# A change to a kernel

A Trainium2 kernel in Tile. Each change is traced through the code before it is run; then its result is given, and at the end why.

## The inputs

From the reference program:

~~~python
D_MODEL = 1024
BATCH = 1
SEQ = 256
DEPTH = 2
HEAD_DIM = 128
HEADS_PER_GROUP = 4
ATT_GROUPS = ((128, 1), (512, 4), (2048, 16))
N_GROUPS = len(ATT_GROUPS)
ATT_WIDTH = N_GROUPS * HEADS_PER_GROUP * HEAD_DIM
ATT_OUT = HEADS_PER_GROUP * HEAD_DIM
ROPE_DIM = HEAD_DIM // 4
ROPE_THETA = 500000.0
NEG_INF = -1e30
HYENA_WIDTH = D_MODEL
HYENA_ORDER = 2
SHORT_CONV = 3
FILTER_EMB = 33
FILTER_HIDDEN = 64
FILTER_INIT_SCALE = 0.05
DECAY_TARGET = 1e-2
FAST_DECAY_PCT = 0.3
SLOW_DECAY_PCT = 1.5
IN_WIDTH = 3 * ATT_WIDTH + 3 * HYENA_WIDTH
N_BRANCH = 2
D_FF = ((8 * D_MODEL // 3 + 255) // 256) * 256
RMS_EPS = 1e-6
kernel_name = "hybrid_dilated_attn_hyena_block"
_drawn_inputs = setup_inputs
def setup_inputs(seed: int = 0) -> dict:
    key = jax.random.key(seed)
    ks = jax.random.split(key, 24)
    def nrm(k, shape, scale):
        return jax.random.normal(k, shape, jnp.float32) * scale
    def gain(k):
        return 1.0 + nrm(k, (DEPTH, D_MODEL), 0.05)
    return {
        "x": nrm(ks[0], (BATCH, SEQ, D_MODEL), 1.0),
        "norm_mix_pre": gain(ks[1]),
        "norm_mix_post": gain(ks[2]),
        "norm_ffn_pre": gain(ks[3]),
        "norm_ffn_post": gain(ks[4]),
        "w_in": nrm(ks[5], (DEPTH, D_MODEL, IN_WIDTH), D_MODEL ** -0.5),
        "conv_w": nrm(ks[6], (DEPTH, SHORT_CONV, 3 * HYENA_WIDTH), SHORT_CONV ** -0.5),
        "conv_b": nrm(ks[7], (DEPTH, 3 * HYENA_WIDTH), 0.02),
        "filt_w1": nrm(ks[8], (DEPTH, FILTER_EMB, FILTER_HIDDEN), FILTER_EMB ** -0.5),
        "filt_b1": nrm(ks[9], (DEPTH, FILTER_HIDDEN), 0.02),
        "filt_freq1": 1.0 + nrm(ks[10], (DEPTH, FILTER_HIDDEN), 0.1),
        "filt_w2": nrm(ks[11], (DEPTH, FILTER_HIDDEN, FILTER_HIDDEN), FILTER_HIDDEN ** -0.5),
        "filt_b2": nrm(ks[12], (DEPTH, FILTER_HIDDEN), 0.02),
        "filt_freq2": 1.0 + nrm(ks[13], (DEPTH, FILTER_HIDDEN), 0.1),
        "filt_w3": nrm(ks[14], (DEPTH, FILTER_HIDDEN, 2 * HYENA_ORDER * HYENA_WIDTH),
                       FILTER_HIDDEN ** -0.5 * FILTER_INIT_SCALE),
        "hyena_bias": nrm(ks[15], (DEPTH, HYENA_ORDER, HYENA_WIDTH), 1.0),
        "w_o_attn": nrm(ks[16], (DEPTH, ATT_OUT, D_MODEL), ATT_OUT ** -0.5),
        "w_o_hyena": nrm(ks[17], (DEPTH, HYENA_WIDTH, D_MODEL), HYENA_WIDTH ** -0.5),
        "w_gate": nrm(ks[18], (DEPTH, D_MODEL, N_BRANCH * D_MODEL), D_MODEL ** -0.5),
        "b_gate": nrm(ks[19], (DEPTH, N_BRANCH * D_MODEL), 0.02),
        "w_out": nrm(ks[20], (DEPTH, D_MODEL, D_MODEL), D_MODEL ** -0.5),
        "w_gate_up": nrm(ks[21], (DEPTH, D_MODEL, 2 * D_FF), D_MODEL ** -0.5),
        "w_down": nrm(ks[22], (DEPTH, D_FF, D_MODEL), D_FF ** -0.5),
    }
def setup_inputs(seed=0):
    import zlib
    import numpy as np
    out = dict(_drawn_inputs(seed))
    spreads = {}
    factors = {'filt_b1': 6.18, 'filt_b2': 6.686, 'filt_freq2': 2.792, 'b_gate': 5.531}
    for name, (base, spread) in spreads.items():
        noise = np.random.default_rng([zlib.crc32(name.encode()), seed]).standard_normal(out[name].shape)
        drawn = base * np.exp(spread * noise) if base else spread * noise
        out[name] = __import__('jax').numpy.asarray(drawn.astype(out[name].dtype))
    for name, factor in factors.items():
        out[name] = (out[name] * factor).astype(out[name].dtype)
    return out
~~~

## The kernel

This version passes the check below.

~~~python
import math
import numpy as np
import concourse.bass as bass
from concourse import mybir
from concourse.masks import make_identity
F32 = mybir.dt.float32
F32R = mybir.dt.float32r
BF16 = mybir.dt.bfloat16
AF = mybir.ActivationFunctionType
OP = mybir.AluOpType
PSUM = bass.MemoryType.PSUM
P = 128
D = 1024
L = 256
DEPTH = 2
KT = D // P
D_FF = 2816
NF = D_FF // P
SCALE = 128 ** -0.5
EPS = 1e-6
MAGIC = 1.5 * 2.0 ** 23
POOL_LO = 5
PC_H, PC_G, PC_OH, PC_OA, PC_OUT, PC_GU, PC_DN = 0, 24, 40, 48, 52, 60, 98
N_PIECES = 120
def trunk(tc, nc, a, out):
    import contextlib
    from collections import deque
    es = contextlib.ExitStack()
    with es:
        es.enter_context(tc.manual_schedule(engines={mybir.EngineType.PE}))
        pool = lambda name, bufs=1, **kw: es.enter_context(tc.tile_pool(name=name, bufs=bufs, **kw))
        cst = pool("cst")
        wp = pool("wp")
        big = pool("big")
        sm = pool("sm")
        ps = pool("ps", space=PSUM)
        def acc():
            return ps.tile([P, 512], F32, tag="ps", bufs=8, name="acc")
        def bigt(dt=F32, name="big"):
            return big.tile([P, 1024], dt, tag="big", bufs=22, name=name)
        def t512(name):
            return sm.tile([P, 512], F32, tag="t512", bufs=7, name=name)
        def r512(name):
            return sm.tile([P, 512], F32R, tag="r512", bufs=8, name=name)
        def f256(name, dt=F32):
            return sm.tile([P, L], dt, tag="f256", bufs=4, name=name)
        def s1(name):
            return sm.tile([P, 1], F32, tag="s1", bufs=12, name=name)
        def mm(o, lT, r, start, stop):
            nc.tensor.matmul(o, lT, r, start=start, stop=stop)
        def mm3(o, lh, ll, rh, rl, start, stop):
            mm(o, lh, rh, start, False)
            mm(o, lh, rl, False, False)
            mm(o, ll, rh, False, stop)
        def hi_of(o, i):
            return nc.scalar.activation(o, i, AF.Copy)
        def lo_of(o, i, h, eng=None):
            (eng or nc.vector).tensor_tensor(o, i, h, op=OP.subtract)
        vtt = nc.vector.tensor_tensor
        ptt = nc.gpsimd.tensor_tensor
        stt = nc.vector.scalar_tensor_tensor
        active, queue = [], deque()
        def tick(most=2):
            while queue and len(active) < most:
                active.append(queue.popleft())
            for g in list(active):
                if next(g, "end") == "end":
                    active.remove(g)
        def drain():
            while active or queue:
                tick()
        TAIL = 6
        LAST = 4
        START = 8
        AHEAD = 3
        RAW = 4
        def order():
            for l in range(DEPTH):
                for p in range(24):
                    yield a["wq"][l, p], 768
                for p in range(PC_H, PC_OH):
                    yield a["wa"][l, p], 1024
                for p in range(24, 48):
                    yield a["wq"][l, p], 768
                for p in range(PC_OH, PC_GU):
                    yield a["wa"][l, p], 1024
                for p in range(8):
                    yield a["wg"][l, p], 768
                for p in range(PC_GU, N_PIECES):
                    yield a["wa"][l, p], 1024
        source = order()
        loaded, halfway, ready = deque(), deque(), deque()
        shared = [True]
        count = [0, 0]
        def load(spare=False):
            nxt = next(source, None)
            if nxt:
                raw = bigt(name="raw") if spare else wp.tile([P, 1024], F32, tag="raw", bufs=RAW, name="raw")
                nc.sync.dma_start(raw[:, :nxt[1]], nxt[0])
                loaded.append((raw, nxt[1]))
        def split_hi():
            if not loaded:
                load()
            if loaded:
                raw, n = loaded.popleft()
                own = count[0] < 4
                if own:
                    h = wp.tile([P, 1024], F32R, tag="hi", bufs=4, name="whi")
                    lo = wp.tile([P, 1024], F32R, tag="lo", bufs=4, name="wlo")
                    count[0] += 1
                else:
                    h, lo = bigt(F32R, name="whi"), bigt(F32R, name="wlo")
                hi_of(h[:, :n], raw[:, :n])
                halfway.append((raw, n, h, lo, own))
        def split_lo(eng=None):
            if halfway:
                raw, n, h, lo, own = halfway.popleft()
                count[1] += 1
                share = shared[0] and count[1] % POOL_LO == 0 or count[1] == 6
                lo_of(lo[:, :n], raw[:, :n], h[:, :n], nc.gpsimd if share else eng)
                ready.append((h, lo, own))
        def prefetch():
            split_hi()
            split_lo()
        def piece(more=True):
            while more and len(ready) < AHEAD:
                n = len(ready)
                prefetch()
                if len(ready) == n:
                    break
            return ready.popleft()
        def done(pc):
            count[0] -= pc[2]
        X = [cst.tile([P, D], F32, name=f"X{i}") for i in range(2)]
        grow = bigt(name="grow")[0:1]
        nc.sync.dma_start(grow, a["gains"][0, 0:1])
        for s in (slice(0, 512), slice(512, 1024)):
            nc.sync.dma_start(X[0][:, s], a["x"][0:P, s])
        ones = cst.tile([1, P], F32, name="ones")
        nc.vector.memset(ones, 1.0)
        ident = cst.tile([P, P], F32, name="ident")
        make_identity(nc, ident)
        mh = cst.tile([P, 1], F32, name="mh")
        nc.vector.memset(mh, -0.5)
        rope = cst.tile([P, 2, 2, 48], F32, name="rope")
        mask = cst.tile([P, 2, 512], BF16, name="mask")
        cw = cst.tile([P, DEPTH, 24, 4], F32, name="cw")
        bgt = cst.tile([P, DEPTH, 16], F32, name="bgt")
        fpar = cst.tile([P, DEPTH, 4], F32, name="fpar")
        fc = bigt(name="fc")
        zT = fc[0:33, 0:256]
        fw1 = fc[0:33, 256:384].rearrange("p (l a) -> p l a", l=DEPTH)
        fw2 = fc[0:64, 384:640].rearrange("p (l a) -> p l a", l=DEPTH)
        dft_h = cst.tile([P, 4, P], F32R, name="dft_h")
        dft_l = cst.tile([P, 4, P], F32R, name="dft_l")
        inv = cst.tile([P, 4, P], F32, name="inv")
        gst = [cst.tile([P, 2, P], F32R, name=f"gst{l}") for l in range(DEPTH)]
        def load_filter_consts():
            nc.sync.dma_start(zT, a["zT"])
            nc.sync.dma_start(fw1, a["fw1"])
            nc.sync.dma_start(fw2, a["fw2"])
            nc.sync.dma_start(fpar, a["fpar"])
            nc.sync.dma_start(bgt, a["bg"])
        def load_consts():
            nc.sync.dma_start(cw, a["cw"])
            nc.sync.dma_start(inv, a["dft"][:, 512:1024].rearrange("p (a b) -> p a b", a=4))
            t = t512("dftraw")
            nc.sync.dma_start(t, a["dft"][:, 0:512])
            hv, lv = (x[:, :, :].rearrange("p a b -> p (a b)") for x in (dft_h, dft_l))
            hi_of(hv, t)
            lo_of(lv, t, hv)
            nc.sync.dma_start(rope, a["rope"])
            t = bigt(name="mask32")
            nc.sync.dma_start(t, a["mask"].rearrange("p a b -> p (a b)"))
            hi_of(mask[:, :, :].rearrange("p a b -> p (a b)"), t)
        def sine(o, pre, n, par, c0):
            arg = f256("arg")[:n]
            nc.vector.tensor_scalar(arg, pre, par[:n, c0:c0 + 1], par[:n, c0 + 1:c0 + 2], op0=OP.add, op1=OP.mult)
            k = f256("kk")[:n]
            nc.vector.tensor_scalar(k, arg, 1.0 / (2 * math.pi), MAGIC, op0=OP.mult, op1=OP.add)
            nc.vector.tensor_scalar(k, k, MAGIC, None, op0=OP.subtract)
            c1 = 6.28125
            c2 = math.floor((2 * math.pi - c1) * 2 ** 21) / 2 ** 21
            c3 = 2 * math.pi - c1 - c2
            for c in (c1, c2, c3):
                stt(arg, k, -c, arg, op0=OP.mult, op1=OP.add)
            nc.vector.tensor_scalar(arg, arg, math.pi, -math.pi, op0=OP.min, op1=OP.max)
            nc.scalar.activation(o, arg, AF.Sin)
        def filter_mlp(l):
            p1 = acc()
            mm(p1[:64, :L], fw1[:, l, :], zT, True, True)
            h1 = f256("h1")[:64]
            sine(h1, p1[:64, :L], 64, fpar[:, l, :], 0)
            yield
            yield
            yield
            yield
            p2 = acc()
            mm(p2[:, :L], fw2[:, l, :], h1, True, True)
            g = f256("g")
            sine(g, p2[:, :L], P, fpar[:, l, :], 2)
            gh = f256("gh", F32R)
            hi_of(gh, g)
            gv = gst[l][:, :, :].rearrange("p a b -> p (a b)")
            hi_of(gv[0:64], g[0:64])
            lo_of(gv[64:128], g[64:128], gh[64:128])
            yield
            yield
        def new_filter(l):
            K = [[[None, None], [None, None]] for v in range(2)]
            fd = bigt(F32R, name="fd")
            def consts():
                t = t512("dftraw")
                nc.sync.dma_start(t, a["dft"][:, 1024:1536])
                hi_of(fd[:, 0:512], t)
                lo_of(fd[:, 512:1024], t, fd[:, 0:512])
                return
                yield
            sh = {}
            return K, [consts()] + [filter_chunk(l, v, cc, K, fd, sh) for cc in range(4) for v in range(2)]
        def filter_chunk(l, v, cc, K, fd, shared):
            w = t512("w3")
            nc.sync.dma_start(w, a["w3"][l, v, cc])
            if v == 0:
                dec = sm.tile([P, 2, 256], F32, tag="dec", bufs=2, name="dec")
                nc.sync.dma_start(dec, a["dec"][cc])
                shared[cc] = dec
            dec = shared[cc]
            bb = sm.tile([P, 256], F32, tag="bb", bufs=1, name="bb")
            nc.sync.dma_start(bb, a["hyb"][l, v, cc * 256:(cc + 1) * 256].partition_broadcast(P))
            if cc % 2 == 0:
                for j in range(2):
                    K[v][j][cc // 2] = bigt(name=f"K{v}{j}{cc // 2}")
            sd = t512("sd")
            h = ptt(sd[:, 0:256], w[:, 0:256], w[:, 256:512], op=OP.add)
            late = l == 1 and cc == 2
            if late and v == 0:
                tc.keep_in_program_order(h)
            ptt(sd[:, 256:512], w[:, 0:256], w[:, 256:512], op=OP.subtract)
            sh, sl = r512("sh"), r512("sl")
            h = hi_of(sh, sd)
            if l == 0 and cc == 0:
                tc.keep_in_program_order(h)
            lo_of(sl, sd, sh, nc.gpsimd)
            for _ in range(4 if late else 2):
                yield
            Dh, Dl = [], []
            for e in range(2):
                h = acc()
                mm(h, gst[l][:, e, :], sh, True, False)
                mm(h, gst[l][:, e, :], sl, False, True)
                d = t512("dd")
                for q in range(2):
                    vtt(d[:, q * 256:(q + 1) * 256], h[:, q * 256:(q + 1) * 256], dec[:, e, :], op=OP.mult)
                dh, dl = r512("dh"), r512("dl")
                hi_of(dh, d)
                lo_of(dl, d, dh)
                Dh.append(dh)
                Dl.append(dl)
            yield
            yield
            hh, cq = cc // 2, cc % 2
            for s in range(2):
                z = acc()
                for e in range(2):
                    b = (2 * s + e) * P
                    mm3(z[:, e * 256:(e + 1) * 256], fd[:, b:b + P], fd[:, 512 + b:512 + b + P],
                        Dh[e][:, s * 256:(s + 1) * 256], Dl[e][:, s * 256:(s + 1) * 256], True, True)
                ev = f256("ev")
                if s == 0:
                    vtt(ev, z[:, 0:256], bb, op=OP.add)
                else:
                    nc.scalar.activation(ev, z[:, 0:256], AF.Copy)
                k0 = K[v][0][hh][:, cq * 512 + s * 256: cq * 512 + s * 256 + 256]
                k1 = K[v][1][hh][:, cq * 512 + s * 256: cq * 512 + s * 256 + 256]
                vtt(k0, z[:, 256:512], ev, op=OP.add)
                if s == 0:
                    vtt(k1, ev, z[:, 256:512], op=OP.subtract)
                else:
                    vtt(k1, z[:, 256:512], ev, op=OP.subtract)
            yield
        def gain(l, n):
            g = bigt(name="gain")
            nc.sync.dma_start(g, a["gains"][l, n].partition_broadcast(P))
            return g
        def square_sum(ss, h, half):
            jk = sm.tile([P, 512], BF16, tag="f256", bufs=4, name="jk")
            nc.scalar.activation(jk, half, AF.Square, scale=D ** -0.5, accum_out=ss[:, h:h + 1])
        def new_sums():
            return sm.tile([P, 2], F32, tag="s2", bufs=4, name="ss")
        def rstd_of(ss):
            v, r = s1("nv"), s1("nr")
            nc.gpsimd.tensor_scalar(v, ss[:, 0:1], ss[:, 1:2], EPS, op0=OP.add, op1=OP.add)
            ptt(r, v, mh, op=OP.pow)
            return r
        HALF = [slice(0, 512), slice(512, 1024)]
        def times_gain(bank, g, h):
            t = t512("pn")
            vtt(t, bank, g[:, HALF[h]], op=OP.mult)
            return t
        def add_to_x(i, t, r):
            for h in range(2):
                stt(X[i][:, HALF[h]], t[h], r, X[i][:, HALF[h]], op0=OP.mult, op1=OP.add)
        def x_rstd(i):
            ss = new_sums()
            for h in range(2):
                square_sum(ss, h, X[i][:, HALF[h]])
            return rstd_of(ss)
        def pre_b(i, r, g):
            u = bigt(name="u")
            for s in HALF:
                gs = g[s.start // 512] if isinstance(g, list) else g[:, s]
                stt(u[:, s], X[i][:, s], r, gs, op0=OP.mult, op1=OP.mult)
            return u
        def ordered():
            return tc.manual_schedule(engines={mybir.EngineType.Activation, mybir.EngineType.DVE,
                                               mybir.EngineType.Pool})
        def to_cols(i, u, U):
            for h in range(2):
                t = acc()
                for q in range(4):
                    nc.tensor.transpose(t[:, q * P:(q + 1) * P], u[:, h * 512 + q * P: h * 512 + (q + 1) * P], ident)
                uh, ul = (x[:, i * 512:(i + 1) * 512] for x in U[h])
                hi_of(uh, t)
                lo_of(ul, t, uh)
        def new_U():
            return [(bigt(F32R, name="UH"), bigt(F32R, name="UL")) for h in range(2)]
        def u_cols(U, k, i=None):
            vs = [x[:, :].rearrange("p (i k n) -> p i k n", i=2, k=4) for x in U[k // 4]]
            return [v[:, :, k % 4, :] if i is None else v[:, i, k % 4, :] for v in vs]
        def col_proj(U):
            pc = piece()
            wh, wl = pc[:2]
            o = acc()[:, :L]
            for k in range(KT):
                s = slice(k * P, (k + 1) * P)
                mm3(o, wh[:, s], wl[:, s], *u_cols(U, k), k == 0, k == KT - 1)
            done(pc)
            return o
        def rows_of(U, o, i, pc, kk, n):
            for k in range(2):
                kt = 2 * kk + k
                w = slice(k * n, (k + 1) * n)
                mm3(o[:, :n], *u_cols(U, kt, i), pc[0][:, w], pc[1][:, w], kt == 0, kt == KT - 1)
        def row_proj(l, n, left, gn, nxt):
            banks = [[acc() for h in range(2)] for i in range(2)]
            g = g2 = None
            def part(k, i, pc, lr, hs=(0, 1)):
                for h in hs:
                    mm3(banks[i][h], lr[0][:, i * P:(i + 1) * P], lr[1][:, i * P:(i + 1) * P],
                        pc[0][:, HALF[h]], pc[1][:, HALF[h]], k == 0, k == n - 1)
            held = []
            tail = TAIL if nxt else LAST
            for k in range(n):
                shared[0] = k < n - tail - 2
                pc, lr = piece(), left(k)
                part(k, 0, pc, lr)
                if k < n - tail:
                    part(k, 1, pc, lr)
                    done(pc)
                    tick()
                else:
                    held.append((k, pc, lr))
                if k == n - 2:
                    g, g2 = gain(l, gn), gain(*nxt) if nxt else None
            with ordered():
                ss = new_sums()
                for h in range(2):
                    square_sum(ss, h, banks[0][h])
                r = rstd_of(ss)
                if nxt:
                    split_hi()
                    for q in range(RAW + 1):
                        load(q >= RAW)
                add_to_x(0, [times_gain(banks[0][h], g, h) for h in range(2)], r)
                if nxt:
                    r = x_rstd(0)
                    split_lo()
                    u0 = pre_b(0, r, g2)
                else:
                    nc.sync.dma_start(out[0:P, :], X[0])
                ss, t, U = new_sums(), [], None
                for h in range(2):
                    for k, pc, lr in held:
                        if nxt and h and k == n - 2:
                            U = new_U()
                            to_cols(0, u0, U)
                        part(k, 1, pc, lr, (h,))
                    square_sum(ss, h, banks[1][h])
                    t.append(times_gain(banks[1][h], g, h))
                for _, pc, _ in held:
                    done(pc)
                r = rstd_of(ss)
                if not nxt:
                    add_to_x(1, t, r)
                    for s in HALF:
                        nc.sync.dma_start(out[P:2 * P, s], X[1][:, s])
                    return None, None
                def second():
                    split_hi()
                    split_lo(nc.gpsimd)
                    split_hi()
                    add_to_x(1, t, r)
                    split_lo()
                    ss2 = new_sums()
                    for h in range(2):
                        square_sum(ss2, h, X[1][:, HALF[h]])
                    split_hi()
                    r2 = rstd_of(ss2)
                    split_lo()
                    return pre_b(1, r2, g2)
                S = start(U, second)
                shared[0] = True
                return U, S
        def start(U, second, at=0):
            o = [[acc() for i in range(2)] for j in range(2)]
            pcs = []
            u1 = None
            for n in range(START):
                pcs.append(piece(not ready))
                rows_of(U, o[n // 4][0], 0, pcs[n], n % 4, 384)
                if n == at:
                    u1 = second()
                elif n == START - 3:
                    prefetch()
                    to_cols(1, u1, U)
                if len(ready) < 2 and n < START - 1:
                    prefetch()
            for n in range(START):
                rows_of(U, o[n // 4][1], 1, pcs[n], n % 4, 384)
                done(pcs[n])
                if len(ready) < 3:
                    prefetch()
            return o
        def ct(T, c, n=1):
            return T[c // 4][:, (c % 4) * L:(c % 4 + n) * L]
        def fold(z):
            f = z.rearrange("p c (r a) -> p c r a", r=4)[:, :, :, 0:32]
            b = z[:, :, ::-1].rearrange("p c (r a) -> p c r a", r=4)[:, :, :, 0:32]
            return f, b
        def conv(v, cc, z, xg, K):
            f, b = fold(z)
            eo = sm.tile([P, 2, 2, P], F32, tag="t512", bufs=7, name="eo")
            ptt(eo[:, 0].rearrange("p c (r a) -> p c r a", r=4), f, b, op=OP.add)
            ptt(eo[:, 1].rearrange("p c (r a) -> p c r a", r=4), f, b, op=OP.subtract)
            yield
            yield
            t = acc()
            for q in range(4):
                nc.tensor.transpose(t[:, q * P:(q + 1) * P], eo[:, q // 2, q % 2, :], ident)
            nh, nl = r512("nh"), r512("nl")
            hi_of(nh, t)
            lo_of(nl, t, nh)
            yield
            yield
            Y = []
            for j in range(2):
                zz = acc()
                for s in range(2):
                    mm3(zz[:, s * 256:(s + 1) * 256], dft_h[:, 2 * s + j, :], dft_l[:, 2 * s + j, :],
                        nh[:, s * 256:(s + 1) * 256], nl[:, s * 256:(s + 1) * 256], True, True)
                Kt = K[v][j][cc // 2][:, (cc % 2) * 512:(cc % 2) * 512 + 512]
                t1, t2 = t512("t1"), t512("t2")
                vtt(t1, zz, Kt, op=OP.mult)
                vtt(t2[:, 0:256], zz[:, 0:256], Kt[:, 256:512], op=OP.mult)
                vtt(t2[:, 256:512], zz[:, 256:512], Kt[:, 0:256], op=OP.mult)
                ptt(t1[:, 0:256], t1[:, 0:256], t1[:, 256:512], op=OP.subtract)
                ptt(t1[:, 256:512], t2[:, 0:256], t2[:, 256:512], op=OP.add)
                Y.append(t1)
            yield
            yield
            pq = acc()
            for c in range(2):
                for s in range(2):
                    w = slice(s * 256 + c * P, s * 256 + (c + 1) * P)
                    for j in range(2):
                        mm(pq[:, w], Y[j][:, w], inv[:, 2 * s + j, :], j == 0, j == 1)
            pe = f256("pe")
            nc.scalar.activation(pe, pq[:, 0:256], AF.Copy)
            ys = t512("ys")
            vtt(ys[:, 0:256], pq[:, 256:512], pe, op=OP.add)
            vtt(ys[:, 256:512], pe, pq[:, 256:512], op=OP.subtract)
            f, b = fold(xg)
            for q, w in enumerate((f, b)):
                ptt(w, w, ys[:, q * 256:(q + 1) * 256].rearrange("p (c r a) -> p c r a", c=2, r=4), op=OP.mult)
            yield
            yield
        def shortconv(l, y, u, c):
            w = [cw[:, l, c, q:q + 1] for q in range(4)]
            nc.scalar.activation(y, u, AF.Identity, bias=w[3], scale=w[1])
            stt(y[:, 64:256], u[:, 0:192], w[0], y[:, 64:256], op0=OP.mult, op1=OP.add)
            stt(y[:, 0:192], u[:, 64:256], w[2], y[:, 0:192], op0=OP.mult, op1=OP.add)
            stt(y[:, 1:64], u[:, 192:255], w[0], y[:, 1:64], op0=OP.mult, op1=OP.add)
            stt(y[:, 192:255], u[:, 1:64], w[2], y[:, 192:255], op0=OP.mult, op1=OP.add)
        def rotary(xq, i):
            xq = xq.rearrange("p (h d) -> p h d", d=P)
            x1, x2 = xq[:, :, 0:16], xq[:, :, 16:32]
            cs, sn = (rope[:, i, q, :].rearrange("p (h d) -> p h d", d=16) for q in range(2))
            rt = sm.tile([P, 4, 48], F32, tag="rt", bufs=2, name="rt")
            v4 = [rt[:, q, :].rearrange("p (h d) -> p h d", d=16) for q in range(4)]
            ptt(v4[0], x1, cs, op=OP.mult)
            ptt(v4[1], x2, sn, op=OP.mult)
            ptt(v4[2], x2, cs, op=OP.mult)
            ptt(v4[3], x1, sn, op=OP.mult)
            ptt(x1, v4[0], v4[1], op=OP.subtract)
            ptt(x2, v4[2], v4[3], op=OP.add)
        def attend(s, qk, vt, OT):
            GG = [bigt(name="G") for _ in range(2)]
            G = [GG[0][:, 0:512], GG[0][:, 512:1024], GG[1][:, 0:512]]
            for g in range(3):
                t = acc()
                for q in range(4):
                    j, i = q // 2, q % 2
                    nc.tensor.transpose(t[:, q * P:(q + 1) * P], qk[i][:, j * 384 + g * P: j * 384 + (g + 1) * P],
                                        ident)
                if g < 2:
                    nc.scalar.activation(G[g], t, AF.Copy)
                else:
                    nc.vector.tensor_copy(G[g], t)
                if g:
                    yield
            S = bigt(name="S")
            for i in range(2):
                sp = acc()
                mm(sp[:, 0:256], G[0][:, i * P:(i + 1) * P], G[0][:, 256:512], True, True)
                for g in (1, 2):
                    mm(sp[:, P + g * P:2 * P + g * P], G[g][:, i * P:(i + 1) * P],
                       G[g][:, 256 + i * P:256 + (i + 1) * P], True, True)
                Si = S[:, HALF[i]]
                mx, nm, den, rd = s1("mx"), s1("nm"), s1("den"), s1("rd")
                nc.vector.tensor_tensor_reduce(out=Si, in0=sp, in1=mask[:, i, :], scale=1.0, scalar=-3.0e38,
                                               op0=OP.add, op1=OP.max, accum_out=mx)
                nc.gpsimd.tensor_scalar(nm, mx, -SCALE, None, op0=OP.mult)
                nc.scalar.activation(Si, Si, AF.Exp, bias=nm, scale=SCALE, accum_out=den)
                nc.vector.reciprocal(rd, den)
                nc.vector.tensor_scalar(Si, Si, rd, None, op0=OP.mult)
            yield
            yield
            yield
            PT = bigt(name="PT")
            for i in range(2):
                t = acc()
                for q in range(4):
                    nc.tensor.transpose(t[:, q * P:(q + 1) * P], S[:, i * 512 + q * P:i * 512 + (q + 1) * P], ident)
                if i:
                    nc.scalar.activation(PT[:, HALF[i]], t, AF.Copy)
                else:
                    nc.vector.tensor_copy(PT[:, HALF[i]], t)
            yield
            op = acc()
            for i in range(2):
                for b in range(4):
                    kt = b if b < 2 else i
                    g = 0 if b < 2 else b - 1
                    w = slice(kt * 384 + g * P, kt * 384 + (g + 1) * P)
                    mm(op[:, i * P:(i + 1) * P], vt[:, w], PT[:, i * 512 + b * P:i * 512 + (b + 1) * P], b == 0, b == 3)
            w = slice(s * L, (s + 1) * L)
            hi_of(OT[0][:, w], op[:, :L])
            lo_of(OT[1][:, w], op[:, :L], OT[0][:, w])
            yield
        def qkv_out(j, i, o, qk, vt):
            if j < 2:
                w = slice(j * 384, (j + 1) * 384)
                nc.scalar.activation(qk[i][:, w], o[:, :384], AF.Copy)
                rotary(qk[i][:, w], i)
            else:
                nc.scalar.activation(vt[:, i * 384:(i + 1) * 384], o[:, :384], AF.Copy)
        def mixer(l, U, o, K):
            qk = [bigt(name="qk") for i in range(2)]
            for j in range(2):
                for i in range(2):
                    qkv_out(j, i, o[j][i], qk, None)
            OT = bigt(F32R, name="OTH"), bigt(F32R, name="OTL")
            def slot(s, qk, then=None):
                vt = bigt(name="vt")
                for j in range(3) if s else (2,):
                    if j == 2 and then:
                        while convs[0]:
                            tick()
                        then()
                    o = [acc() for i in range(2)]
                    for kk in range(4):
                        pc = piece()
                        for i in range(2):
                            rows_of(U, o[i], i, pc, kk, 384)
                        done(pc)
                        if kk < 3:
                            tick()
                    for i in range(2):
                        qkv_out(j, i, o[i], qk, vt)
                    tick()
                return attend(s, qk, vt, OT)
            queue.append(slot(0, qk))
            queue.append(slot(1, [bigt(name="qk") for i in range(2)]))
            convs = [4]
            X1 = [bigt(name="X1") for h in range(2)]
            X2 = [bigt(name="X2") for h in range(2)]
            for cc in range(4):
                hv = t512("hv")
                for T, c0 in ((None, 0), (X1, 8), (X2, 16)):
                    for q in range(2):
                        c = 2 * cc + q
                        shortconv(l, ct(T, c) if T else hv[:, q * L:(q + 1) * L], col_proj(U), c0 + c)
                        tick()
                x1c, x2c = (ct(T, 2 * cc, 2).rearrange("p (c n) -> p c n", c=2) for T in (X1, X2))
                hvc = hv[:, :].rearrange("p (c n) -> p c n", c=2)
                def both(cc=cc, hvc=hvc, x1c=x1c, x2c=x2c):
                    yield from conv(0, cc, hvc, x1c, K)
                    yield from conv(1, cc, x1c, x2c, K)
                    convs[0] -= 1
                queue.append(both())
            GT = [bigt(name="GT") for h in range(4)]
            for c in range(16):
                nc.scalar.activation(ct(GT, c), col_proj(U), AF.Sigmoid, bias=bgt[:, l, c:c + 1])
                tick()
            ZH, ZL = [], []
            def z_split():
                for h in range(2):
                    zh, zl = bigt(F32R, name="zh"), bigt(F32R, name="zl")
                    hi_of(zh, X2[h])
                    lo_of(zl, X2[h], zh)
                    ZH.append(zh)
                    ZL.append(zl)
            for s in (2, 3):
                att = slot(s, [bigt(name="qk") for i in range(2)], z_split if s == 3 else None)
                queue.append(att)
            for c in range(8):
                pc = piece()
                wh, wl = pc[:2]
                o = acc()
                for k in range(KT):
                    s = slice(k * P, (k + 1) * P)
                    mm3(o[:, :L], wh[:, s], wl[:, s], ct(ZH, k), ct(ZL, k), k == 0, k == KT - 1)
                done(pc)
                vtt(ct(GT, 8 + c), ct(GT, 8 + c), o[:, :L], op=OP.mult)
                tick()
            drain()
            MH = [bigt(F32R, name="MH") for h in range(2)]
            ML = [bigt(F32R, name="ML") for h in range(2)]
            for c in range(8):
                if c % 2 == 0:
                    pc = piece()
                    wh, wl = pc[:2]
                o = acc()
                for k in range(4):
                    s = slice((c % 2) * 512 + k * P, (c % 2) * 512 + (k + 1) * P)
                    mm3(o[:, :L], wh[:, s], wl[:, s], ct([OT[0]], k), ct([OT[1]], k), k == 0, k == 3)
                if c % 2:
                    done(pc)
                g0 = ct(GT, c)
                vtt(g0, g0, o[:, :L], op=OP.mult)
                ptt(g0, g0, ct(GT, 8 + c), op=OP.add)
                hi_of(ct(MH, c), g0)
                lo_of(ct(ML, c), g0, ct(MH, c))
            return row_proj(l, KT, lambda k: (ct(MH, k), ct(ML, k)), 1, (l, 2))
        def ffn(l, U, o):
            HF = [bigt(name="HF") for f in range(6)]
            hn = [sm.tile([P, 384], F32, tag="t512", bufs=7, name="hn") for i in range(2)]
            for i in range(2):
                sl = sm.tile([P, 384], F32, tag="t512", bufs=7, name="sl")
                nc.scalar.activation(sl, o[0][i][:, :384], AF.Silu)
                vtt(hn[i], o[1][i][:, :384], sl, op=OP.mult)
            def first():
                yield
                for f in range(3):
                    if f != 1:
                        t = acc()
                    for i in range(2):
                        c = (f % 2) * L + i * P
                        nc.tensor.transpose(t[:, c:c + P], hn[i][:, f * P:(f + 1) * P], ident)
                    if f:
                        w = (f % 2) * L + L
                        nc.scalar.activation(HF[0][:, (f - f % 2) * L:(f + 1) * L], t[:, :w], AF.Copy)
                yield
            queue.appendleft(first())
            for f in range(3, NF):
                oa, ob = col_proj(U), col_proj(U)
                sl = f256("silu")
                nc.scalar.activation(sl, oa, AF.Silu)
                vtt(ct(HF, f), ob, sl, op=OP.mult)
                tick()
            def left(f):
                hs = r512("hs") if f % 2 else sm.tile([P, 512], F32R, tag="hs", bufs=5, name="hs")
                hi_of(hs[:, :L], ct(HF, f))
                lo_of(hs[:, L:], ct(HF, f), hs[:, :L])
                return hs[:, :L], hs[:, L:]
            return row_proj(l, NF, left, 3, (l + 1, 0) if l + 1 < DEPTH else None)
        g = [acc() for h in range(2)]
        for h in range(2):
            mm(g[h], ones, grow[:, HALF[h]], True, True)
        for n in range(START):
            load(n >= RAW)
            if n == 3:
                nc.sync.dma_start(X[1], a["x"][P:2 * P, :])
        load_filter_consts()
        shared[0] = False
        with ordered():
            u0 = pre_b(0, x_rstd(0), g)
            prefetch()
            U = new_U()
            to_cols(0, u0, U)
            prefetch()
            S = start(U, lambda: pre_b(1, x_rstd(1), g), 3)
        shared[0] = True
        K, jobs = new_filter(0)
        queue.extend(filter_mlp(l) for l in range(DEPTH))
        queue.extend(jobs)
        load_consts()
        for l in range(DEPTH):
            U, S = mixer(l, U, S, K)
            if l + 1 < DEPTH:
                K, jobs = new_filter(l + 1)
                queue.extend(jobs[:5])
            U, S = ffn(l, U, S)
            queue.extend(jobs[5:])
            jobs = []
PERM = 4 * (np.arange(L) % 64) + np.arange(L) // 64
def _tables():
    c = {}
    inv = (np.float32(500000.0) ** (-np.arange(0, 32, 2, dtype=np.float32) / np.float32(32))).astype(np.float32)
    ang = PERM.astype(np.float32)[:, None] * inv[None, :]
    rope = np.stack([np.cos(ang), np.sin(ang)], 1).astype(np.float32)
    rope = np.tile(rope, (1, 1, 3)).reshape(2, P, 2, 48).transpose(1, 0, 2, 3)
    c["rope"] = np.ascontiguousarray(rope)
    mask = np.full((P, 2, 512), -1e30, np.float32)
    for i in range(2):
        tq = PERM[i * P:(i + 1) * P][:, None]
        ok0 = np.abs(tq - PERM[None, :]) <= 64
        tk = PERM[i * P:(i + 1) * P][None, :]
        ok1 = (tq % 4 == tk % 4) & (np.abs(tq - tk) <= 256)
        ok2 = (tq % 16 == tk % 16) & (np.abs(tq - tk) <= 1024)
        mask[:, i, :][np.concatenate([ok0, ok1, ok2], 1)] = 0.0
    c["mask"] = mask
    m = np.arange(P)
    n = 4 * (m % 32) + m // 32
    freq = 2 * np.pi * (np.arange(256) + 0.5) / 512
    fr = [freq[:P], freq[255 - m]]
    blocks = []
    for fn in (np.cos, np.sin):
        for j in range(2):
            blocks.append(fn((n[:, None] - 127.5) * fr[j][None, :]))
    for fn in (np.cos, np.sin):
        for j in range(2):
            blocks.append(fn(fr[j][:, None] * (n[None, :] - 127.5)) / 256)
    for fn in (np.cos, np.sin):
        for e in range(2):
            blocks.append(fn((2 * m[:, None] + e) * freq[None, :P]))
    c["dft"] = np.concatenate(blocks, 1).astype(np.float32)
    t = np.linspace(0.0, 1.0, L, dtype=np.float32)[:, None]
    w = (2.0 * np.pi * np.arange(L, dtype=np.float32)[:, None] / L).astype(np.float32)
    f = np.linspace(1e-4, 15, 16, dtype=np.float32)[None, :]
    z = np.concatenate([t, np.cos(f * w), -np.sin(f * w)], -1).astype(np.float32)
    eo = np.concatenate([np.arange(0, L, 2), np.arange(1, L, 2)])
    c["zT"] = np.ascontiguousarray(z[eo].T)
    deltas = np.linspace(math.log(1e-2) / 1.5, math.log(1e-2) / 0.3, D, dtype=np.float32)
    dec = np.exp(-t * np.abs(deltas)[None, :]).astype(np.float32)[eo]
    c["dec"] = np.ascontiguousarray(dec.reshape(2, P, 4, 256).transpose(2, 1, 0, 3))
    return c
def _col_pieces(w):
    k, n = w.shape
    return w.reshape(k // P, P, n // P, P).transpose(2, 1, 0, 3).reshape(n // P, P, k)
def _pack(i):
    d = _tables()
    d["x"] = np.ascontiguousarray(i["x"][0][PERM])
    d["gains"] = np.stack([i["norm_mix_pre"], i["norm_mix_post"], i["norm_ffn_pre"], i["norm_ffn_post"]], 1)
    wa = np.empty((DEPTH, N_PIECES, P, 1024), np.float32)
    wq = np.empty((DEPTH, 48, P, 768), np.float32)
    wg = np.empty((DEPTH, 8, P, 768), np.float32)
    for l in range(DEPTH):
        win = i["w_in"][l]
        hv, x1, x2 = (_col_pieces(win[:, 4608 + q * D:4608 + (q + 1) * D]) for q in range(3))
        for cc in range(4):
            c = slice(2 * cc, 2 * cc + 2)
            wa[l, PC_H + 6 * cc:PC_H + 6 * cc + 6] = np.concatenate([hv[c], x1[c], x2[c]])
        wa[l, PC_G:PC_G + 16] = _col_pieces(i["w_gate"][l])
        wa[l, PC_OH:PC_OH + 8] = _col_pieces(i["w_o_hyena"][l])
        wa[l, PC_OA:PC_OA + 4] = _col_pieces(i["w_o_attn"][l]).reshape(4, 2, P, 512).transpose(0, 2, 1, 3).reshape(
            4, P, 1024)
        wa[l, PC_OUT:PC_OUT + 8] = i["w_out"][l].reshape(8, P, D)
        gu = i["w_gate_up"][l].reshape(D, 2, D_FF)
        wg[l] = gu[:, :, :384].reshape(4, 2, P, 2, 384).transpose(3, 0, 2, 1, 4).reshape(8, P, 768)
        for q in range(2):
            wa[l, PC_GU + q:PC_DN:2] = _col_pieces(gu[:, q, 384:])
        wa[l, PC_DN:PC_DN + NF] = i["w_down"][l].reshape(NF, P, D)
        q = win[:, :4608].reshape(4, 2, P, 3, 3, 4, P)
        wq[l] = q.transpose(5, 3, 0, 2, 1, 4, 6).reshape(48, P, 768)
    d["wa"], d["wq"], d["wg"] = wa, wq, wg
    cwb = np.concatenate([i["conv_w"], i["conv_b"][:, None, :]], 1)
    d["cw"] = np.ascontiguousarray(cwb.reshape(DEPTH, 4, 24, P).transpose(3, 0, 2, 1))
    d["bg"] = np.ascontiguousarray(i["b_gate"].reshape(DEPTH, 16, P).transpose(2, 0, 1))
    fp = np.stack([i["filt_b1"], i["filt_freq1"], i["filt_b2"], i["filt_freq2"]], -1)
    d["fpar"] = np.ascontiguousarray(np.concatenate([fp, fp], 1).transpose(1, 0, 2))
    d["fw1"] = np.ascontiguousarray(i["filt_w1"].transpose(1, 0, 2))
    w2 = i["filt_w2"]
    d["fw2"] = np.ascontiguousarray(np.concatenate([w2, w2], 2).transpose(1, 0, 2))
    w3 = i["filt_w3"].reshape(DEPTH, 64, 2, 2, 4, 256).transpose(0, 2, 4, 1, 3, 5)
    w3 = w3.reshape(DEPTH, 2, 4, 64, 512)
    d["w3"] = np.ascontiguousarray(np.concatenate([w3, w3], 3))
    d["hyb"] = i["hyena_bias"]
    return d
_OUT_SHAPE = (L, D)
def kernel(**inputs):
    import concourse.bacc as _bacc
    import concourse.tile as _tile
    from concourse.bass_utils import run_bass_kernel_spmd as _run
    arrays = {k: np.ascontiguousarray(v) for k, v in _pack({k: np.asarray(v) for k, v in inputs.items()}).items()}
    nc = _bacc.Bacc("TRN2", target_bir_lowering=False, num_devices=1)
    feeds, aps = {}, {}
    for name, v in arrays.items():
        feeds[f"in_{name}_dram"] = v
        aps[name] = nc.dram_tensor(f"in_{name}_dram", v.shape, mybir.dt.from_np(v.dtype), kind="ExternalInput").ap()
    out = nc.dram_tensor("out_0_dram", _OUT_SHAPE, F32, kind="ExternalOutput").ap()
    with _tile.TileContext(nc, schedule_with_timeline_sim=True) as tc:
        trunk(tc, nc, aps, out)
    r = _run(nc, [feeds], core_ids=[0])
    y = r.results[0]["out_0_dram"]
    res = np.empty((1, L, D), np.float32)
    res[0, PERM] = y
    return res
~~~

## The check

Each version is built for the chip and then run in the instruction-level simulator with its race detector on. The run must end, and the outputs must be finite and agree with the reference within bounds. A version can fail by a data race, a semaphore race, a deadlock, NaN or inf, wrong values, a read of memory that it has not written, or a refusal by the build. The simulator fills memory that was never written with NaN and refuses most reads of bytes that still belong to an earlier tile. Tile gives a tile its slot at its first write; tiles of one tag take their slots in the order in which the code first writes them, while other ready work may be reordered; a deadlock over slots is found when the kernel is built.

## Change 1, to the kernel above

~~~diff
--- before.py
+++ after.py
@@ -37,7 +37,7 @@
         def acc():
             return ps.tile([P, 512], F32, tag="ps", bufs=8, name="acc")
         def bigt(dt=F32, name="big"):
-            return big.tile([P, 1024], dt, tag="big", bufs=22, name=name)
+            return big.tile([P, 1024], dt, tag="big", bufs=18, name=name)
         def t512(name):
             return sm.tile([P, 512], F32, tag="t512", bufs=7, name=name)
         def r512(name):
@@ -320,23 +320,30 @@
                 t = acc()
                 for q in range(4):
                     nc.tensor.transpose(t[:, q * P:(q + 1) * P], u[:, h * 512 + q * P: h * 512 + (q + 1) * P], ident)
-                uh, ul = (x[:, i * 512:(i + 1) * 512] for x in U[h])
+                uh, ul = (U[h][:, w + i * 512:w + (i + 1) * 512] for w in (0, 1024))
                 hi_of(uh, t)
                 lo_of(ul, t, uh)
         def new_U():
-            return [(bigt(F32R, name="UH"), bigt(F32R, name="UL")) for h in range(2)]
+            return [big.tile([P, 2048], F32R, tag="U", bufs=2, name="U") for h in range(2)]
         def u_cols(U, k, i=None):
-            vs = [x[:, :].rearrange("p (i k n) -> p i k n", i=2, k=4) for x in U[k // 4]]
-            return [v[:, :, k % 4, :] if i is None else v[:, i, k % 4, :] for v in vs]
-        def col_proj(U):
+            v = U[k // 4][:, :].rearrange("p (q i k n) -> p q i k n", q=2, i=2, k=4)
+            return v[:, :, :, k % 4, :] if i is None else (v[:, 0, i, k % 4, :], v[:, 1, i, k % 4, :])
+        def wide(o, wh, wl, both, start, stop):
+            mm(o, wh, both, start, False)
+            mm(o[:, :L], wl, both[:, 0], False, stop)
+        def halves(y, o):
+            nc.scalar.activation(y, o[:, L:], AF.Copy)
+            vtt(y, o[:, :L], y, op=OP.add)
+        def col_proj(U, y):
             pc = piece()
             wh, wl = pc[:2]
-            o = acc()[:, :L]
+            o = acc()
             for k in range(KT):
                 s = slice(k * P, (k + 1) * P)
-                mm3(o, wh[:, s], wl[:, s], *u_cols(U, k), k == 0, k == KT - 1)
+                wide(o, wh[:, s], wl[:, s], u_cols(U, k), k == 0, k == KT - 1)
             done(pc)
-            return o
+            halves(y, o)
+            return y
         def rows_of(U, o, i, pc, kk, n):
             for k in range(2):
                 kt = 2 * kk + k
@@ -434,6 +441,8 @@
             return o
         def ct(T, c, n=1):
             return T[c // 4][:, (c % 4) * L:(c % 4 + n) * L]
+        def parts(T, c):
+            return T[c // 2][:, (c % 2) * 512:(c % 2) * 512 + 512].rearrange("p (q n) -> p q n", q=2)
         def fold(z):
             f = z.rearrange("p c (r a) -> p c r a", r=4)[:, :, :, 0:32]
             b = z[:, :, ::-1].rearrange("p c (r a) -> p c r a", r=4)[:, :, :, 0:32]
@@ -485,7 +494,8 @@
                 ptt(w, w, ys[:, q * 256:(q + 1) * 256].rearrange("p (c r a) -> p c r a", c=2, r=4), op=OP.mult)
             yield
             yield
-        def shortconv(l, y, u, c):
+        def shortconv(l, y, U, c):
+            u = col_proj(U, sm.tile([P, L], F32, tag="hs", bufs=5, name="uc"))
             w = [cw[:, l, c, q:q + 1] for q in range(4)]
             nc.scalar.activation(y, u, AF.Identity, bias=w[3], scale=w[1])
             stt(y[:, 64:256], u[:, 0:192], w[0], y[:, 64:256], op0=OP.mult, op1=OP.add)
@@ -554,9 +564,9 @@
                     g = 0 if b < 2 else b - 1
                     w = slice(kt * 384 + g * P, kt * 384 + (g + 1) * P)
                     mm(op[:, i * P:(i + 1) * P], vt[:, w], PT[:, i * 512 + b * P:i * 512 + (b + 1) * P], b == 0, b == 3)
-            w = slice(s * L, (s + 1) * L)
-            hi_of(OT[0][:, w], op[:, :L])
-            lo_of(OT[1][:, w], op[:, :L], OT[0][:, w])
+            w = parts(OT, s)
+            hi_of(w[:, 0], op[:, :L])
+            lo_of(w[:, 1], op[:, :L], w[:, 0])
             yield
         def qkv_out(j, i, o, qk, vt):
             if j < 2:
@@ -570,7 +580,7 @@
             for j in range(2):
                 for i in range(2):
                     qkv_out(j, i, o[j][i], qk, None)
-            OT = bigt(F32R, name="OTH"), bigt(F32R, name="OTL")
+            OT = [bigt(F32R, name="OT") for _ in range(2)]
             def slot(s, qk, then=None):
                 vt = bigt(name="vt")
                 for j in range(3) if s else (2,):
@@ -600,7 +610,7 @@
                 for T, c0 in ((None, 0), (X1, 8), (X2, 16)):
                     for q in range(2):
                         c = 2 * cc + q
-                        shortconv(l, ct(T, c) if T else hv[:, q * L:(q + 1) * L], col_proj(U), c0 + c)
+                        shortconv(l, ct(T, c) if T else hv[:, q * L:(q + 1) * L], U, c0 + c)
                         tick()
                 x1c, x2c = (ct(T, 2 * cc, 2).rearrange("p (c n) -> p c n", c=2) for T in (X1, X2))
                 hvc = hv[:, :].rearrange("p (c n) -> p c n", c=2)
@@ -611,16 +621,17 @@
                 queue.append(both())
             GT = [bigt(name="GT") for h in range(4)]
             for c in range(16):
-                nc.scalar.activation(ct(GT, c), col_proj(U), AF.Sigmoid, bias=bgt[:, l, c:c + 1])
+                g = col_proj(U, ct(GT, c))
+                nc.scalar.activation(g, g, AF.Sigmoid, bias=bgt[:, l, c:c + 1])
                 tick()
-            ZH, ZL = [], []
+            Z = []
             def z_split():
-                for h in range(2):
-                    zh, zl = bigt(F32R, name="zh"), bigt(F32R, name="zl")
-                    hi_of(zh, X2[h])
-                    lo_of(zl, X2[h], zh)
-                    ZH.append(zh)
-                    ZL.append(zl)
+                for c in range(0, 8, 2):
+                    Z.append(bigt(F32R, name="Z"))
+                    zh, zl = (Z[-1][:, :].rearrange("p (c q n) -> p c q n", c=2, q=2)[:, :, q] for q in range(2))
+                    x = ct(X2, c, 2).rearrange("p (c n) -> p c n", c=2)
+                    hi_of(zh, x)
+                    lo_of(zl, x, zh)
             for s in (2, 3):
                 att = slot(s, [bigt(name="qk") for i in range(2)], z_split if s == 3 else None)
                 queue.append(att)
@@ -630,9 +641,11 @@
                 o = acc()
                 for k in range(KT):
                     s = slice(k * P, (k + 1) * P)
-                    mm3(o[:, :L], wh[:, s], wl[:, s], ct(ZH, k), ct(ZL, k), k == 0, k == KT - 1)
+                    wide(o, wh[:, s], wl[:, s], parts(Z, k), k == 0, k == KT - 1)
                 done(pc)
-                vtt(ct(GT, 8 + c), ct(GT, 8 + c), o[:, :L], op=OP.mult)
+                y = sm.tile([P, L], F32, tag="hs", bufs=5, name="yh")
+                halves(y, o)
+                ptt(ct(GT, 8 + c), ct(GT, 8 + c), y, op=OP.mult)
                 tick()
             drain()
             MH = [bigt(F32R, name="MH") for h in range(2)]
@@ -644,11 +657,13 @@
                 o = acc()
                 for k in range(4):
                     s = slice((c % 2) * 512 + k * P, (c % 2) * 512 + (k + 1) * P)
-                    mm3(o[:, :L], wh[:, s], wl[:, s], ct([OT[0]], k), ct([OT[1]], k), k == 0, k == 3)
+                    wide(o, wh[:, s], wl[:, s], parts(OT, k), k == 0, k == 3)
                 if c % 2:
                     done(pc)
+                y = sm.tile([P, L], F32, tag="hs", bufs=5, name="ya")
+                halves(y, o)
                 g0 = ct(GT, c)
-                vtt(g0, g0, o[:, :L], op=OP.mult)
+                vtt(g0, g0, y, op=OP.mult)
                 ptt(g0, g0, ct(GT, 8 + c), op=OP.add)
                 hi_of(ct(MH, c), g0)
                 lo_of(ct(ML, c), g0, ct(MH, c))
@@ -674,10 +689,10 @@
                 yield
             queue.appendleft(first())
             for f in range(3, NF):
-                oa, ob = col_proj(U), col_proj(U)
-                sl = f256("silu")
-                nc.scalar.activation(sl, oa, AF.Silu)
-                vtt(ct(HF, f), ob, sl, op=OP.mult)
+                sl = col_proj(U, f256("silu"))
+                nc.scalar.activation(sl, sl, AF.Silu)
+                hf = col_proj(U, ct(HF, f))
+                ptt(hf, hf, sl, op=OP.mult)
                 tick()
             def left(f):
                 hs = r512("hs") if f % 2 else sm.tile([P, 512], F32R, tag="hs", bufs=5, name="hs")
~~~

### Trace

1. Hunks in order.
- `bigt`: tag "big" goes from 22 to 18 slots of 4 KiB.
- `to_cols`, `new_U`, `u_cols`: U leaves tag "big" for a new tag "U", 2 slots of [P, 2048] F32R; hi is at columns 0..1023, lo at 1024..2047.
- `wide`, `halves`, `col_proj(U, y)`: each product uses a full 512-column PSUM bank and lands in an SBUF `y`.
- `parts`, `attend`, OT: hi and lo interleaved per 256 columns.
- `shortconv`: takes U, with `uc` under tag "hs".
- GT loop: in place on `ct(GT, c)`.
- `z_split`: four Z tiles of tag "big" replace two zh and two zl.
- w_o loops: `yh`, `ya` in tag "hs"; one multiply moves to Pool.
- ffn: `silu` tile and `ct(HF, f)` become destinations of `col_proj`.

2. Space. Old big: 22 × 4096 = 90112 B per partition. New: 18 × 4096 + 2 × 8192 = 90112 B. Tag "hs" still has a [P, 512] F32R tile of 2048 B as its maximum. The total is unchanged.

3. Are the new matmul operands legal? `wide(o, wh, ...)` streams `both`, which for U is [P, q=2, i=2, 128], 512 columns, into one 2 KiB bank; the second matmul streams `both[:, 0]`, 256 columns, into `o[:, :L]`. The Trainium skill's PSUM page caps a matmul at 512 fp32 in one bank, so both fit. For k = 0 the first has start=True over all 512 columns and the second adds onto columns 0..255. For k = 7, the stop sits on the narrow matmul; the skill says the last flag has no effect on hardware. Columns 256..511 hold wh·lo, columns 0..255 hold wh·hi + wl·hi.

4. `halves`: ScalarE copies `o[:, L:]` to `y`, then DVE adds `o[:, :L]` from PSUM and `y` from SBUF. There is one PSUM input, as the DVE needs. The Pool multiplies read `y` and GT, or `hf` and `sl`, all in SBUF. The sum equals the former three products.

5. Indices. `to_cols` writes columns `w + i*512` for w in (0, 1024); `u_cols` views "(q i k n)", strides 1024, 512, 128, 1. These match. `parts(OT, s)`, s = 0, 1, 3: tile 0 cols 0, tile 0 cols 512, tile 1 cols 512; each is written by `attend` and read by `parts(OT, k)`. Z: c = 0, 2, 4, 6 makes Z[0..3] as (c q n), and `parts(Z, k)` takes Z[k//2] at (k%2)*512, the same layout.

6. Tag "U" has two slots and `new_U` needs both. The old U's last reader is slot 3's `rows_of` before `drain()`, or ffn's last `col_proj`; both precede `row_proj`. So U itself obtains its slots.

7. Is 18 enough where the old U was already dead? Formerly its four slots were free to other big tiles between its last read and `to_cols(0, u0, U)`. That window lies in `row_proj`, up to `u0 = pre_b(0, r, g2)`. Three calls matter: the mixer's in both layers and layer 0's ffn's.

8. Pieces in `row_proj`, TAIL = 6. In steady state `piece()` fills `ready` to 3, pops one, and `done` drops it: at most three outstanding, all own (`count[0] < 4`). For ffn, n = 22. At k = 16 the piece is held and two remain ready (17, 18). k = 17 prefetches piece 19, the fourth own one. k = 18 prefetches piece 20 into "big", k = 19 piece 21, k = 20 and k = 21 the next two. Thus four pieces sit in "big": 8 tiles. `split_hi()` after the loop has count 4, so a ninth pair comes from "big" (its lo is written by `split_lo` before `u0`): 10 tiles. `load(q >= RAW)` at q = 4 takes a spare raw: 11. `g` and `g2`: 13.

9. Mixer call, n = 8: the same progression (held 2..7; pieces 6, 7 and two ready in "big"). 13 plus MH 2 and ML 2 = 17; K, OT and GT have had their last reads. `u0` is the 18th. It fits exactly.

10. ffn call at l = 0. HF: every `left(k)` has been issued before the `ordered()` block, so all six can be released. However, `queue.extend(jobs[:5])` ran before this ffn: `consts` and chunks cc = 0, 1 for v = 0, 1. Is this work finished by then? Ticks are 19 in the `col_proj` loop plus 16 in `row_proj`; each chunk needs six steps, two running at once, so yes. cc = 0 allocates `K[v][j][0]`: 2 × 2 = 4 tiles, read by the layer 1 convs. `fd` is read by `jobs[5:]`, queued only after `ffn` returns. These are 5 live tiles.

11. Sum before `u0`: 10 + 1 + 2 + 4 + 1 = 18. All 18 slots are occupied and `u0` would be the 19th. With 22 slots it fitted; the four U tiles then needed 23, but `u0` is released by its transposes before the last UL write, giving 22. That agrees with the passing constant.

12. Can any of the 18 be released without `u0`?
- Pieces 20 and 21: their last readers are `part(k, 1, pc, lr, (1,))`, placed on the PE after `to_cols(0, u0, U)` at `h and k == n - 2`. PE is in manual order, and those transposes read `u0`.
- Pieces 16..19 finish earlier, but their tiles are own ones in `wp`.
- Two ready pieces, the ninth pair and the spare raw are consumed in `second` and `start`, later on the ordered engines and PE.
- `g` is needed by `times_gain(banks[1][h], g, h)`, a DVE instruction after `u0`'s own write under `ordered()`; `g2` is read by `u0` itself and by `pre_b(1, ...)`.
- K and `fd` wait for layer 1.
None precedes `u0`. DVE waits for a slot, PE waits for `u0`, and the slots wait for both.

13. Remaining places. `start` and mixer run with U live, so the former 22 − 4 = 18 for others is the same limit there. Z keeps four tiles and OT two. The new "hs" tiles (`uc`, `yh`, `ya`) end with their consumer in the same iteration.

14. The arithmetic and layouts hold. The slot cycle at layer 0's ffn `row_proj` arises on every schedule, since the orders are fixed. The forecast is a deadlock over "big" slots, found at build.

Verdict before the run: it deadlocks (chance of passing: 9 in 100).

### Result

The version deadlocked.

~~~text
DeadlockException: Deadlock detected!
Tile bb_6440 (needed by I-6441, InstDMACopy from kernel.py::230) is waiting for a slot of tag 'bb' (without tag= or offset=, a tile's tag is its name) of pool 'sm' (bufs=1); all of that tag's slots are held by bb_6427.
Tile raw_6299 (needed by I-6300, InstDMACopy from kernel.py::99) is waiting for a slot of tag 'raw' (without tag= or offset=, a tile's tag is its name) of pool 'wp' (bufs=4); all of that tag's slots are held by raw_6111, raw_6113, raw_6115, raw_6117.
Tile u_6137 (needed by I-6138, InstTensorScalarPtr from kernel.py::313) is waiting for a slot of tag 'big' of pool 'big' (bufs=18); all of that tag's slots are held by K000_4546, K010_4547, K100_4685, K110_4686, fd_4411, gain_6076, gain_6078, raw_6119, whi_6033, whi_6048, whi_6063, whi_6082, whi_6108, wlo_6034, wlo_6049, wlo_6064, wlo_6083, wlo_6109.
If the tiles on a line above must be live at the same time, raise bufs= for their tag or give some of them another tag.
  line 828, in kernel: with _tile.TileContext(nc, schedule_with_timeline_sim=True) as tc:
~~~

## Trying a fix

Steps 8 to 12 already found it: `u_6137` is `u0`, and the 18 holders of 'big' are step 11's sum. The 'bb' and 'raw' waits follow. One slot is missing; `raw_6119`, the spare load, is the only holder that is mere read-ahead, so it can go.

~~~diff
--- before.py
+++ after.py
@@ -378,6 +378,6 @@
                 if nxt:
                     split_hi()
-                    for q in range(RAW + 1):
-                        load(q >= RAW)
+                    for q in range(RAW):
+                        load()
                 add_to_x(0, [times_gain(banks[0][h], g, h) for h in range(2)], r)
                 if nxt:
~~~

Without the spare, 17 tiles are live and `u0` takes slot 18; PE then finishes the held pieces and frees their slots before `u1`. `split_hi` fetches the missing weight later through tag 'raw', in the same order, and space does not grow. `start` peaks near 16 tiles with U outside 'big'. The margin is zero at `u0`; an unseen fault in layer 1 or in the wide matmuls, whose upper columns never get a stop flag, remains possible. Chance of passing: 82 in 100.

The patched version passed the check.

The run confirms that one slot was short: without the spare, `u0` fits in 18, and the stop flags of `wide` passed too. It was not run on a chip. The patch cures the fault for the check and gives up one weight's early load, in the mixer's `row_proj` too. "The only holder that is mere read-ahead" is false: the two ready pairs and the ninth pair are also read ahead. That the 'bb' and 'raw' waits follow is likely, not shown.

## Why change 1 failed

The rule is that a tile waits until a slot of its tag is released. Where fixed engine orders put every release of that tag behind the waiting write, the wait never ends. Fewer live tiles, more slots, another tag for some of the tiles, or an order that puts a release before the write would each end it. Before the change, `bufs=22` held U under the same tag: its four slots were lent out while U was dead, and its last tile could take the slot that `u0` gave back after its transposes.

On a chip. The build stops while the instructions are being ordered, so no program exists and nothing reaches a chip.

The trace in hindsight. Steps 8 to 12 decided it; their total of 18 and their classes of holder hold. The "ninth pair" of steps 8 and 12 is a count of all live pairs: four own pairs in `wp`, four in "big", and the one from `split_hi()`, which is the fifth in "big". Steps 7 and 13 are too narrow for the mixer: U is dead from slot 3's last `rows_of`, so the window also covers the w_o loops and `drain()`. The patched version passed through that stretch in both layers. Step 11's account of 22 slots recounts correctly. Step 9's tight count was not contradicted: the reported stop lay past layer 0's mixer call, and the patched version leaves that call one slot to spare. The run of the patched version also shows that no second fault that this check would report was hidden behind the deadlock.

To carry over. When a buffer leaves a shared tag for its own and the shared count falls by the same bytes, count the live tiles at the points where that buffer was dead, since its slots were being lent to others there. Check also whether any holder's last reader sits behind the waiting write in a fixed engine order.
